# A change to a kernel

A Trainium2 kernel in Tile for eight cores. Each change is traced through the code before it is run; then its result is given, and at the end why.

## The inputs

From the reference program:

~~~python
D_MODEL = 1024
BATCH = 1
SEQ = 256
DEPTH = 1
N_META = 16
LEAD = 128
N_PAD = LEAD - N_META
M_HEADS = 4
M_HEAD_DIM = D_MODEL // M_HEADS
M_INNER = M_HEADS * M_HEAD_DIM
CONV_W = 4
CHUNK = 64
F_BIAS_LO = 3.0
F_BIAS_HI = 6.0
A_HEADS = 8
A_HEAD_DIM = D_MODEL // (2 * A_HEADS)
A_VDIM = 2 * A_HEAD_DIM
A_INNER = A_HEADS * A_VDIM
Q_BLOCK = 128
N_EXPERTS = 16
N_GROUPS = 4
EXPERTS_PER_GROUP = N_EXPERTS // N_GROUPS
TOP_K = 2
D_EXPERT = D_MODEL
DN_ALPHA = (2 * DEPTH) ** 0.25
DN_BETA = (8 * DEPTH) ** -0.25
LN_EPS = 1e-5
NEG = -1e30
SPLITS = (M_INNER, M_INNER, M_HEADS, M_HEADS, A_INNER, A_INNER, A_INNER, D_MODEL, D_MODEL)
D_IN = 7176
kernel_name = 'hybrid_mlstm_diffattn_groupmoe_block'
~~~

The reference program's inputs, by name, type and shape, before any split over the cores:

~~~text
x: bfloat16 [1, 256, 1024]
meta_tokens: bfloat16 [16, 1024]
ln_in_g: bfloat16 [1024]
ln_in_b: bfloat16 [1024]
w_in: bfloat16 [1, 1024, 7176]
conv_w: bfloat16 [1, 4, 1024]
conv_b: bfloat16 [1, 1024]
wq_m: bfloat16 [1, 4, 256, 256]
wk_m: bfloat16 [1, 4, 256, 256]
wv_m: bfloat16 [1, 4, 256, 256]
b_i: bfloat16 [1, 4]
b_f: bfloat16 [1, 4]
m_norm_g: bfloat16 [1, 1024]
lam_q1: bfloat16 [1, 64]
lam_k1: bfloat16 [1, 64]
lam_q2: bfloat16 [1, 64]
lam_k2: bfloat16 [1, 64]
a_norm_g: bfloat16 [1, 128]
w_branch_m: bfloat16 [1, 1024, 1024]
w_branch_a: bfloat16 [1, 1024, 1024]
w_out: bfloat16 [1, 1024, 1024]
ln1_g: bfloat16 [1, 1024]
ln1_b: bfloat16 [1, 1024]
ln2_g: bfloat16 [1, 1024]
ln2_b: bfloat16 [1, 1024]
w_router: bfloat16 [1024, 16]
router_bias: bfloat16 [16]
w_gate_e: bfloat16 [1, 16, 1024, 1024]
w_up_e: bfloat16 [1, 16, 1024, 1024]
w_down_e: bfloat16 [1, 16, 1024, 1024]
~~~

## The kernel

This version passes the check below.

~~~python
import concourse.bass as bass
from concourse import mybir
BF, H, F = mybir.dt.bfloat16, mybir.dt.float16, mybir.dt.float32
AF = mybir.ActivationFunctionType
OP = mybir.AluOpType
AX = mybir.AxisListType
CORES = ("core_a", "core_b", "hbm")
HEADS = ("core_a", "core_b")
G8 = [list(range(8))]
ALPHA = 2.0 ** 0.25
EPS = 1e-5
CAP = 64
LAM0 = 0.8 - 0.6
NEG = -1e30
DEPTH = 4
HOLD = {16: "ya", 17: "ym", 22: "part", 28: "h1", 30: "wt"}
def input_shard_spec():
    return {
        "conv_w": (None, None, HEADS),
        "conv_b": (None, HEADS),
        "wq_m": (None, HEADS, None, None),
        "wk_m": (None, HEADS, None, None),
        "wv_m": (None, HEADS, None, None),
        "b_i": (None, HEADS),
        "b_f": (None, HEADS),
        "m_norm_g": (None, HEADS),
        "w_branch_m": (None, None, CORES),
        "w_branch_a": (None, None, CORES),
        "w_out": (None, CORES, None),
        "w_gate_e": (None, CORES, None, None),
        "w_up_e": (None, CORES, None, None),
        "w_down_e": (None, CORES, None, None),
    }
def kernel(tc, ins, outs):
    nc = tc.nc
    pid = nc.partition_id()
    V, S, T, P, Y = nc.vector, nc.scalar, nc.tensor, nc.gpsimd, nc.sync
    TOK = ((0, 0, 16), (1, 16, 128), (2, 144, 128))
    with tc.sbuf_pool(name="sb", bufs=1) as sb, tc.psum_pool(name="ps", bufs=8) as ps, tc.manual_schedule():
        def bank(name, dt=F):
            return ps.tile([128, 512] if dt == F else [128, 1024], dt, name=name, tag="bank")
        def tl(name, shape, dt=F, tag=None):
            return sb.tile([128, *shape], dt, name=name, tag=tag or name)
        def warm(n, width=128):
            wb = bank("wb")
            for _ in range(n):
                T.matmul(wb[:, :width], lhsT=ones16[:, :128], rhs=ones16[:, :width], start=True, stop=True)
        sync = mybir.DependencyInfo(mybir.DependencyClass.Sync, mybir.DependencyReason.DATA)
        def after(inst, dep):
            tc.add_manual_dep(inst.ins, dep.ins.name, sync, reason="load order")
        win = ins["w_in"][0]
        def wload(name, n, start):
            t = tl(name, [8, n], BF, tag=name)
            Y.dma_start(out=t[:], in_=win[:, bass.ds(start, n)].rearrange("(k p) n -> p k n", p=128))
            return t
        ones16 = tl("ones16", [272], H)
        V.memset(ones16[:], 1.0)
        prow = sb.tile([16, 128], BF, name="prow")
        prow2 = sb.tile([16, 128], BF, name="prow2")
        V.memset(prow2[:], 0.0)
        xt = tl("xt", [2, 1024], BF, tag="xt")
        x3 = ins["x"][0].rearrange("(t p) d -> p t d", p=128)
        for c in range(2):
            Y.dma_start(out=xt[:, 0, c * 512 : c * 512 + 512], in_=x3[:, 0, c * 512 : c * 512 + 512])
        Y.dma_start(out=xt[:, 1], in_=x3[:, 1])
        S.preload_act_table_set("natural_log_exp_and_others")
        xme = tl("xme", [128], BF)
        S.dma_start(out=xme[:], in_=ins["meta_tokens"].rearrange("i (k d) -> (i k) d", k=8))
        S.dma_start(out=prow[0:8], in_=ins["ln_in_g"][:].rearrange("(k p) -> k p", p=128))
        S.dma_start(out=prow[8:16], in_=ins["ln_in_b"][:].rearrange("(k p) -> k p", p=128))
        I32 = mybir.dt.int32
        iof, io8, io32 = tl("iof", [128], H), tl("io8", [128], H), tl("io32", [128], H)
        pin, pii, pcl = tl("pin", [1], I32), tl("pii", [2], I32), tl("pcl", [3])
        kw = dict(allow_small_or_imprecise_dtypes=True)
        P.iota(pin[:], [[0, 1]], base=0, channel_multiplier=1)
        P.iota(iof[:], [[1, 128]], base=0, channel_multiplier=0, **kw)
        P.iota(io8[:], [[1, 16], [0, 8]], base=0, channel_multiplier=0, **kw)
        P.iota(io32[:], [[0, 4], [1, 32]], base=0, channel_multiplier=0, **kw)
        io4 = sb.tile([4, 128], H, name="io4")
        P.iota(io4[:], [[1, 4], [0, 32]], base=0, channel_multiplier=0, **kw)
        V.tensor_scalar(pii[:, 0:1], pin[:], 3, None, OP.logical_shift_right)
        V.tensor_scalar(pii[:, 1:2], pin[:], 31, None, OP.bitwise_and)
        V.tensor_copy(out=pcl[:, 0:1], in_=pin[:])
        V.tensor_copy(out=pcl[:, 1:3], in_=pii[:])
        id16t, tri = tl("id16", [128], H), tl("tri", [272], H)
        id16 = id16t[:]
        V.tensor_scalar(id16, iof[:], pcl[:, 0:1], None, OP.is_equal)
        a48s = tl("a48s", [256])
        V.tensor_scalar(a48s[:, 128:256], io8[:], pcl[:, 1:2], 0.125, OP.is_equal, OP.mult)
        idb = tl("idb", [128], BF)
        V.tensor_copy(out=idb[:], in_=id16)
        m3 = tl("m3", [384], BF)
        maskt = tl("maskt", [128], BF)
        maskd = maskt[:]
        iota1 = tl("iota1", [CAP], H)
        sel4 = sb.tile([4, 128], BF, name="sel4")
        bif = sb.tile([1, 2], BF, name="bif")
        P.dma_start(out=bif[:, 0:1], in_=ins["b_i"][:, :])
        P.dma_start(out=bif[:, 1:2], in_=ins["b_f"][:, :])
        P.dma_start(out=prow2[0:8], in_=ins["conv_w"][0].rearrange("t (j p) -> (t j) p", p=128))
        P.dma_start(out=prow2[10:11], in_=ins["a_norm_g"][:, :])
        head, half = pid // 2, pid % 2
        wxm = wload("wxm", 256, head * 256)
        w8 = tl("w8", [8, 8], BF)
        Y.dma_start(out=w8[:], in_=win[:, 2048:2056].rearrange("(k p) n -> p k n", p=128))
        wva = tl("wva", [8, 130], BF)
        Y.dma_start(
            out=wva[:, :, 0:128],
            in_=win[:, bass.ds(pid * 128 + 4104, 128)].rearrange("(k p) n -> p k n", p=128),
        )
        wka = wload("wka", 128, pid * 128 + 3080)
        wqa = wload("wqa", 128, pid * 128 + 2056)
        def hload(name):
            t = tl(name, [2, 256], BF)
            Y.dma_start(out=t[:], in_=ins[name][0, 0].rearrange("(i p) e -> p i e", p=128))
            return t
        wk, wq, wv = hload("wk_m"), hload("wq_m"), hload("wv_m")
        wo = wload("wo", 256, head * 256 + 1024)
        wga = wload("wga", 128, pid * 128 + 5128)
        wgb = wload("wgb", 128, pid * 128 + 6152)
        wba = tl("wba", [8, 128], BF)
        Y.dma_start(out=wba[:], in_=ins["w_branch_a"][0].rearrange("(p k) n -> p k n", p=128))
        wbm = tl("wbm", [8, 128], BF)
        Y.dma_start(out=wbm[:].rearrange("p (m j) n -> p m (j n)", j=2), in_=ins["w_branch_m"][0].rearrange("(m p j) n -> p m (j n)", p=128, j=2))
        wout = tl("wout", [1024], BF)
        chunks = [Y.dma_start(out=wout[:], in_=ins["w_out"][0])]
        we = {nm: [tl(f"{nm}{e}", [8, 1024], BF) for e in range(2)] for nm in ("w_gate_e", "w_up_e", "w_down_e")}
        held = {}
        def chunk(out, in_):
            d = Y.dma_start(out=out, in_=in_)
            n = len(chunks)
            if n in HOLD:
                held[HOLD[n]] = d
            if len(chunks) >= DEPTH:
                after(d, chunks[-DEPTH])
            chunks.append(d)
        for e in range(2):
            for nm in ("w_gate_e", "w_up_e"):
                for k in range(8):
                    chunk(we[nm][e][:, k], ins[nm][0, e, k * 128 : k * 128 + 128])
        for c0, n in ((0, 512), (512, 256), (768, 256)):
            ks = 1024 // n
            for k in range(0, 8, ks):
                for e in range(2):
                    chunk(
                        we["w_down_e"][e][:, k : k + ks, c0 : c0 + n],
                        ins["w_down_e"][0, e, k * 128 : (k + ks) * 128, c0 : c0 + n].rearrange(
                            "(k p) n -> p k n", p=128
                        ),
                    )
        epst = tl("epst", [1])
        V.memset(epst[:], EPS)
        epsr = sb.tile([1, 131], F, name="epsr")
        V.memset(epsr[:, 0:128], 1.0)
        V.memset(epsr[:, 128:129], 0.0)
        V.memset(epsr[:, 129:130], EPS)
        V.memset(epsr[:, 130:131], 0.0)
        mh = tl("mh", [4])
        V.memset(mh[:], -0.5)
        zer = tl("zer", [272])
        zt = tl("zt", [3, 2])
        V.memset(zt[:], 0.0)
        nb2 = tl("nb2", [3, 2])
        V.memset(nb2[:], 0.0)
        xm = tl("xm", [2, 275], H)
        V.memset(xm[:, :, 0:3], 0.0)
        vm = tl("vm", [3, 257], H)
        V.memset(vm[:, :, 256:257], 1.0)
        sel = tl("sel", [1024], BF)
        def prsqrt(out, var, n, scale=1.0):
            ve = tl(out.tensor.name + "_ve", [4])
            V.tensor_scalar(ve[:, :n], var, scale, EPS, OP.mult, OP.add)
            P.tensor_tensor(out, ve[:, :n], mh[:, :n], OP.pow)
        def arsqrt(out, var):
            S.activation(out, var, AF.Ln, bias=epst[:])
            S.activation(out, out, AF.Exp, scale=-0.5)
        cbrow = sb.tile([1, 256], BF, name="cbrow")
        ea = tl("ea", [8, 256], H, tag="ea")
        em = tl("em", [8, 256], H, tag="em")
        comb = tl("comb", [2, 16])
        xn = tl("xn", [2, 1024], H, tag="xn")
        xnm = tl("xnm", [128], H)
        st = tl("st", [2, 6])
        mv = tl("mv", [2])
        rs0 = tl("rs0", [1])
        warm(38)
        for c in range(2):
            V.bn_stats(st[:, c], xt[:, 0, c * 512 : c * 512 + 512])
        V.bn_aggr(mv[:], st[:].rearrange("p c s -> p (c s)"))
        prsqrt(rs0[:], mv[:, 1:2], 1)
        P.dma_start(out=cbrow[:], in_=ins["conv_b"][:, :])
        mgb, mgc = tl("mgb", [2], BF), tl("mgc", [2])
        P.dma_start(out=mgb[:], in_=ins["m_norm_g"][0].rearrange("(p j) -> p j", j=2))
        lamt = sb.tile([1, 4, 64], BF, name="lamt")
        for n, nm in enumerate(["lam_q1", "lam_k1", "lam_q2", "lam_k2"]):
            P.dma_start(out=lamt[:, n], in_=ins[nm][:, :])
        sx = tl("sx", [2])
        V.tensor_scalar(em[:, 0:4].rearrange("p a b -> p (a b)"), xt[:, 1], 1.0, 0.0, OP.mult, OP.add, accum_out=sx[:, 0:1])
        S.activation(xn[:, 1], xt[:, 1], AF.Square, accum_out=sx[:, 1:2])
        ms6, ms2 = tl("ms6", [6]), tl("ms2", [2])
        V.bn_stats(ms6[:], xme[:])
        pps = bank("pps", H)
        ppsb = pps[:].bitcast(BF)
        T.transpose(ppsb[:, :16], prow[:], idb[:16, :16])
        pcol = tl("pcol", [32])
        V.tensor_scalar(xn[:, 0], xt[:, 0], mv[:, 0:1], rs0[:], OP.subtract, OP.mult)
        m1x, nv1, rs1, mrs = tl("m1x", [2]), tl("nv1", [1]), tl("rs1", [1]), tl("mrs", [1])
        V.tensor_scalar(m1x[:], sx[:], 1.0 / 1024, None, OP.mult)
        V.scalar_tensor_tensor(nv1[:], m1x[:, 0:1], m1x[:, 0:1], m1x[:, 1:2], OP.mult, OP.subtract)
        V.tensor_copy(out=pcol[:, 0:16], in_=ppsb[:, :16])
        V.bn_aggr(ms2[:], ms6[:])
        V.scalar_tensor_tensor(ms2[:, 1:2], ms2[:, 0:1], ms2[:, 0:1], ms2[:, 1:2], OP.mult, OP.add)
        tps = [[bank(f"tp{k}", H) for k in range(4)], [bank(f"tq{k}", H) for k in range(2)]]
        hT = tl("hT", [8, 272], H)
        def hslot(k, t):
            n = 4 if t else 2
            return tps[t][k // n][:, (k % n) * 128 : (k % n) * 128 + 128]
        def evac(eng, k, t):
            dst = hT[:, k, 16 + t * 128 : 144 + t * 128]
            if eng is S:
                S.activation(dst, hslot(k, t), AF.Identity, bias=pcol[:, 8 + k : 9 + k], scale=pcol[:, k : k + 1])
            else:
                V.tensor_scalar(dst, hslot(k, t), pcol[:, k : k + 1], pcol[:, 8 + k : 9 + k], OP.mult, OP.add)
        for k in (0, 4, 1, 5, 2, 6, 3, 7):
            T.transpose(hslot(k, 0), xn[:, 0, k * 128 : k * 128 + 128], id16)
        mp = bank("mp")
        T.matmul(mp[:, :2], lhsT=a48s[:, 128:256], rhs=ms2[:], start=True, stop=True)
        warm(20)
        T.transpose(ppsb[:, 16:32], prow2[:], idb[:16, :16])
        S.activation(rs1[:], nv1[:], AF.Ln, bias=epst[:], scale=-1.0)
        S.activation(rs1[:], rs1[:], AF.Exp, scale=-0.5)
        evac(V, 0, 0)
        V.tensor_scalar(xn[:, 1], xt[:, 1], m1x[:, 0:1], rs1[:], OP.subtract, OP.mult)
        evac(V, 1, 0)
        mm2, mvv = tl("mm2", [2]), tl("mvv", [1])
        V.tensor_copy(out=mm2[:], in_=mp[:, :2])
        V.scalar_tensor_tensor(mvv[:], mm2[:, 0:1], mm2[:, 0:1], mm2[:, 1:2], OP.mult, OP.subtract)
        for k in (2, 3):
            evac(V, k, 0)
        for k in (4, 5):
            evac(S, k, 0)
        S.activation(mrs[:], mvv[:], AF.Ln, bias=epst[:], scale=-1.0)
        S.activation(mrs[:], mrs[:], AF.Exp, scale=-0.5)
        V.tensor_scalar(xnm[:], xme[:], mm2[:, 0:1], mrs[:], OP.subtract, OP.mult)
        for k in (6, 7):
            evac(S, k, 0)
        for k in (4, 5, 6, 7, 0, 1, 2, 3):
            T.transpose(hslot(k, 1), xn[:, 1, k * 128 : k * 128 + 128], id16)
        warm(6)
        mt = bank("mt", H)
        T.transpose(mt[:, :128], xnm[:], id16)
        warm(18)
        for k in (0, 1, 2, 3):
            evac(V, k, 1)
        for k in (4, 5, 6, 7):
            evac(S, k, 1)
        mtv = mt[:, :128].rearrange("p (i k) -> p k i", k=8)
        hm = tl("hm", [8, 16])
        V.tensor_tensor(hm[:], mtv, pcol[:, 0:8].unsqueeze(2).to_broadcast([128, 8, 16]), OP.mult)
        V.tensor_tensor(hT[:, :, 0:16], hm[:], pcol[:, 8:16].unsqueeze(2).to_broadcast([128, 8, 16]), OP.add)
        cc1 = tc.collective(replica_groups=G8, shared_outs=[ea[:].rearrange("p k f -> p (k f)"), em[:]], sems=2)
        cc = cc1.__enter__()
        V.tensor_copy(
            out=wva[:, :, 128:130],
            in_=w8[:].rearrange("p k (g h) -> p k g h", g=2)[:, :, :, bass.ds(head, 1)].rearrange("p k g h -> p k (g h)"),
        )
        P.tensor_copy(out=mgc[:], in_=mgb[:])
        hTo = tl("hTo", [8, 128], H)
        P.tensor_copy(out=hTo[:], in_=hT[:, :, bass.ds(half * 128 + 16, 128)])
        wr = tl("wr", [8, 16], BF)
        P.dma_start(out=wr[:].rearrange("p (k j) n -> p k (j n)", j=2), in_=ins["w_router"][:, :].rearrange("(k p j) n -> p k (j n)", p=128, j=2))
        rb = sb.tile([32, 16], BF, name="rb")
        P.dma_start(out=rb[:], in_=ins["router_bias"][:].unsqueeze(0).to_broadcast([32, 16]))
        lnrow = sb.tile([4, 4, 256], BF, name="lnrow")
        for n, nm in enumerate(["ln1_g", "ln1_b", "ln2_g", "ln2_b"]):
            src = ins[nm]
            src = src[:] if len(src.shape) == 1 else src[0]
            P.dma_start(out=lnrow[:, n], in_=src.rearrange("(q f) -> q f", q=4))
        P.memset(sel[:], 0.0)
        P.tensor_scalar(a48s[:, 0:128], io32[:], pcl[:, 2:3], 0.25, OP.is_equal, OP.mult)
        P.tensor_scalar(iota1[:], iof[:, :CAP], 1.0, None, OP.add)
        lnp = tl("lnp", [4, 256], BF, tag="wo")
        s4a = tl("s4a", [8, 256], H, tag="xt")
        tok = tl("tok", [2, 1024], H, tag="xn")
        xps = []
        for j in range(2):
            xp = bank("xp")
            for k in range(8):
                T.matmul(xp[:, :272], lhsT=wxm[:, k, j * 128 : j * 128 + 128], rhs=hT[:, k], start=k == 0, stop=k == 7)
            (V.tensor_copy if j else S.copy)(out=xm[:, j, 3:275], in_=xp[:, :272])
        bb = bank("bb")
        bifb = tl("bifb", [2])
        T.matmul(bb[:, 0:2], lhsT=ones16[0:1, :128], rhs=bif[:], start=True, stop=True)
        V.tensor_copy(out=bifb[:], in_=bb[:, 0:2])
        va = tl("va", [3, 128], H)
        for t, o, n in TOK:
            vp = bank("vp")
            for k in range(8):
                T.matmul(vp[:n, :130], lhsT=hT[:, k, o : o + n], rhs=wva[:, k], start=k == 0, stop=k == 7)
            V.tensor_tensor(zt[:n, t], vp[:n, 128:130], bifb[:n], OP.add)
            if t == 0:
                V.memset(zer[:], 0.0)
                V.tensor_scalar(tri[:, 0:128], iof[:], pcl[:, 0:1], None, OP.is_ge)
                V.memset(tri[:, 128:272], 1.0)
            if t == 1:
                V.tensor_scalar(maskd, iof[:], pcl[:, 0:1], NEG, OP.is_gt, OP.mult)
                V.memset(m3[:, 0:128], NEG)
                V.tensor_scalar(m3[:, 128:256], iof[:], pcl[:, 0:1], NEG, OP.is_lt, OP.mult)
                V.memset(m3[:, 256:384], 0.0)
            if t == 2:
                zabs, zmin = tl("zabs", [3]), tl("zmin", [3])
                V.scalar_tensor_tensor(zabs[:], zt[:, :, 1], -1.0, zt[:, :, 1], OP.mult, OP.min)
                V.tensor_scalar(zmin[:], zt[:, :, 1], 0.0, None, OP.min)
                ez, lz = tl("ez", [3]), tl("lz", [3])
                S.activation(ez[:], zabs[:], AF.Exp)
                S.activation(lz[:], ez[:], AF.Ln, bias=1.0)
            S.copy(out=va[:n, t], in_=vp[:n, :128])
        gates = tl("gates", [2, 3])
        V.tensor_copy(out=gates[:, 0], in_=zt[:, :, 0])
        V.tensor_tensor(gates[:, 1], lz[:], zmin[:], OP.subtract)
        ghl = tl("ghl", [2, 2, 3], H)
        V.tensor_copy(out=ghl[:, 0], in_=gates[:])
        V.tensor_tensor(ghl[:, 1], gates[:], ghl[:, 0], OP.subtract)
        S.preload_act_table_set("exp_and_others")
        kap = bank("kap")
        for k in range(8):
            T.matmul(kap[:, :272], lhsT=wka[:, k], rhs=hT[:, k], start=k == 0, stop=k == 7)
        qaT = tl("qaT", [256], H)
        kaT = tl("kaT", [272], H)
        V.tensor_copy(out=kaT[:], in_=kap[:, :272])
        lp, lsum = sb.tile([1, 2, 64], F, name="lp"), sb.tile([1, 2], F, name="lsum")
        lex, nl1, nlam = sb.tile([1, 2], F, name="lex"), sb.tile([1, 1], F, name="nl1"), tl("nlam", [1])
        for z in range(2):
            V.tensor_tensor_reduce(lp[:, z], lamt[:, 2 * z], lamt[:, 2 * z + 1], 1.0, 0.0, OP.mult, OP.add, lsum[:, z : z + 1])
        S.activation(lex[:], lsum[:], AF.Exp)
        V.scalar_tensor_tensor(nl1[:], lex[:, 1:2], -LAM0, lex[:, 0:1], OP.add, OP.subtract)
        V.tensor_copy(out=pcol[:, 16:32], in_=ppsb[:, 16:32])
        dw = tl("dw", [8, 128], BF)
        for n in range(8):
            V.tensor_scalar(dw[:, n], idb[:], pcol[:, 16 + n : 17 + n], None, OP.mult)
        qap = bank("qap")
        for k in range(8):
            T.matmul(qap[:, :256], lhsT=wqa[:, k], rhs=hT[:, k, 16:272], start=k == 0, stop=k == 7)
        S.mul(qaT[:], qap[:, :256], 0.125)
        gbc = bank("gbc")
        gcol = bank("gcol")
        first = True
        for t, o, n in TOK:
            for z in range(2):
                T.matmul(
                    gbc[:, o:272], lhsT=ghl[:n, z, 1, t : t + 1].to_broadcast([n, 128]), rhs=tri[:n, 0 : 272 - o],
                    start=first, stop=False, skip_group_check=True,
                )
                first = False
                T.matmul(
                    gbc[:, o : o + n], lhsT=ghl[:n, z, 0, t : t + 1].to_broadcast([n, 128]), rhs=id16[:n, :n],
                    start=False, stop=t == 2 and z == 1, skip_group_check=True,
                )
        for t, o, n in TOK:
            for t2, o2, n2 in TOK[: t + 1]:
                lt = tri[:n2, 0:n] if t2 == t else tri[:n2, 128 : 128 + n]
                T.matmul(gcol[:n, 2 * t : 2 * t + 2], lhsT=lt, rhs=ghl[:n2, :, 1, t2], start=t2 == 0, stop=t2 == t)
        xc = tl("xc", [2, 272], H)
        cps = []
        def conv(j):
            cp = bank("cp")
            for tap in range(4):
                T.matmul(cp[:, :272], lhsT=dw[:, tap * 2 + j], rhs=xm[:, j, tap : tap + 272], start=tap == 0, stop=False)
            T.matmul(cp[:, :272], lhsT=cbrow[:, j * 128 : j * 128 + 128], rhs=ones16[0:1, :], start=False, stop=True)
            th = tl(f"th{j}", [272])
            S.activation(th[:], cp[:, :272], AF.Tanh, scale=0.5)
            cps.append((cp, th))
        def silu(j):
            cp, th = cps[j]
            V.scalar_tensor_tensor(xc[:, j], th[:], 1.0, cp[:, :272], OP.add, OP.mult)
        att, sss = [], []
        def scores(t):
            L = 144 + 128 * t
            nm, ax, sm = tl(f"nm{t}", [2]), tl(f"ax{t}", [2, 272], H), tl(f"sm{t}", [2])
            for z in range(2):
                s_ = bank("s_")
                T.matmul(
                    s_[:, :L], lhsT=qaT[z * 64 : z * 64 + 64, t * 128 : t * 128 + 128], rhs=kaT[z * 64 : z * 64 + 64, :L],
                    start=True, stop=False, skip_group_check=True,
                )
                T.matmul(s_[:, L - 128 : L], lhsT=idb[:], rhs=maskd, start=False, stop=True, skip_group_check=True)
                V.tensor_reduce(nm[:, z : z + 1], s_[:, :L], AX.X, OP.max, negate=True)
                sss.append(s_)
            att.append((ax, sm, nm))
        def exps(t):
            L = 144 + 128 * t
            ax, sm, nm = att[t]
            for z in range(2):
                S.activation(ax[:, z, :L], sss[2 * t + z][:, :L], AF.Exp, bias=nm[:, z : z + 1], accum_out=sm[:, z : z + 1])
        nbc = tl("nbc", [272])
        V.tensor_tensor_scan(nbc[:], gbc[:, :272], zer[:], 0.0, OP.max, OP.add)
        ET = tl("ET", [3, 128])
        nlp = bank("nlp")
        T.matmul(nlp[:, 0:1], lhsT=epsr[:, 0:128], rhs=nl1[:], start=True, stop=True)
        scores(0)
        V.tensor_copy(out=nlam[:], in_=nlp[:, 0:1])
        V.tensor_copy(out=nb2[:16, 0], in_=gcol[:16, 0:2])
        V.tensor_copy(out=nb2[:, 1:3].rearrange("p a b -> p (a b)"), in_=gcol[:, 2:6])
        nB = tl("nB", [3])
        V.tensor_tensor(nB[:], nb2[:, :, 0], nb2[:, :, 1], OP.add)
        Gc = tl("Gc", [3])
        V.tensor_tensor(Gc[:], nB[:], gates[:, 0], OP.add)
        nown = tl("nown", [128])
        V.tensor_copy(out=nown[:], in_=nbc[:, bass.ds(half * 128 + 16, 128)])
        earg = tl("earg", [2, 128])
        V.tensor_tensor(
            earg[:],
            m3[:, bass.ds(half * 128, 256)].rearrange("p (a b) -> p a b", a=2),
            nown[:].unsqueeze(1).to_broadcast([128, 2, 128]),
            OP.subtract,
        )
        V.tensor_scalar(sel4[:], io4[:], pcl[:4, 0:1], None, OP.is_equal)
        conv(0)
        exps(0)
        conv(1)
        silu(0)
        S.activation(ET[:16, 0], nown[:16], AF.Exp, bias=Gc[:16, 0:1], scale=-1.0)
        S.activation(ET[:, 1], earg[:, 1], AF.Exp, bias=Gc[:, 1:2])
        S.activation(ET[:, 2], earg[:, 0], AF.Exp, bias=Gc[:, 2:3])
        silu(1)
        xco = tl("xco", [2, 128], H)
        V.tensor_copy(out=xco[:], in_=xc[:, :, bass.ds(half * 128 + 16, 128)])
        scores(1)
        kT = tl("kT", [2, 272], H)
        qT = tl("qT", [2, 128], H)
        qp = bank("qp")
        kps = []
        for j in range(2):
            kp = bank("kp")
            for i in range(2):
                T.matmul(kp[:, :272], lhsT=wk[:, i, j * 128 : j * 128 + 128], rhs=xc[:, i], start=i == 0, stop=i == 1)
            kps.append(kp)
        for j in range(2):
            for i in range(2):
                T.matmul(
                    qp[:, j * 128 : j * 128 + 128], lhsT=wq[:, i, j * 128 : j * 128 + 128], rhs=xco[:, i],
                    start=i == 0, stop=i == 1,
                )
        S.mul(kT[:, 0], kps[0][:, :272], 0.5 / 16)
        S.mul(kT[:, 1], kps[1][:, :272], 0.5 / 16)
        V.tensor_scalar(qT[:].rearrange("p a b -> p (a b)"), qp[:, :256], 0.5, None, OP.mult)
        exps(1)
        junk, ncol, nBo, emn = tl("junk", [128]), tl("ncol", [1]), tl("nBo", [1]), tl("emn", [1])
        dgs = []
        def diag(t):
            rc = tl(f"rc{t}", [2])
            V.reciprocal(rc[:], att[t][1][:])
            dg = tl(f"dg{t}", [2, 128], H)
            V.tensor_scalar(dg[:, 0], id16, rc[:, 0:1], None, OP.mult)
            V.tensor_scalar(dg[:, 1], id16, rc[:, 1:2], nlam[:], OP.mult, OP.mult)
            dgs.append(dg)
        ats = []
        def weights_t(t):
            at = tl(f"at{t}", [3, 128], H)
            ap_, am_ = bank("ap"), bank("am")
            for kt, o, n in TOK[: t + 2]:
                for z in range(2):
                    dst = ap_[:, kt * 128 - 128 : kt * 128] if kt else am_[:16, :128]
                    T.matmul(
                        dst, lhsT=att[t][0][:, z, o : o + n], rhs=dgs[t][:, z],
                        start=z == 0, stop=z == 1,
                    )
            V.tensor_copy(out=at[:16, 0], in_=am_[:16, 0:128])
            S.copy(out=at[:, 1 : t + 2].rearrange("p a b -> p (a b)"), in_=ap_[:, : 128 * (t + 1)])
            ats.append(at)
        oa, osq, orow = tl("oa", [128]), tl("osq", [2]), tl("orow", [2, 128], H)
        ops = []
        def attend(t):
            o_ = bank("o_")
            for kt, o, n in TOK[: t + 2]:
                T.matmul(o_[:, :128], lhsT=ats[t][:n, kt], rhs=va[:n, kt], start=kt == 0, stop=kt == t + 1)
            S.activation(oa[:], o_[:, :128], AF.Square, accum_out=osq[:, t : t + 1])
            V.tensor_copy(out=orow[:, t], in_=o_[:, :128])
            if t:
                ors = tl("ors", [2])
                prsqrt(ors[:], osq[:], 2, scale=1.0 / 128)
                ops.extend([ors[:, 0:1], ors[:, 1:2]])
        vps = []
        for t, o, n in TOK:
            vp = bank("vmp")
            for i in range(2):
                T.matmul(vp[:n, :256], lhsT=xm[:, i, 3 + o : 3 + o + n], rhs=wv[:, i], start=i == 0, stop=i == 1)
            vps.append(vp)
        sp = bank("sp")
        for t, o, n in TOK:
            for j in range(2):
                T.matmul(sp[:n, t * 128 : t * 128 + 128], lhsT=kT[:, j, o : o + n], rhs=qT[:, j], start=j == 0, stop=j == 1)
        diag(0)
        for t, o, n in TOK:
            (V.tensor_copy if t == 1 else S.copy)(out=vm[:n, t, :256], in_=vps[t][:n, :256])
        diag(1)
        WT = tl("WT", [3, 128], H)
        V.tensor_tensor(WT[:16, 0], sp[:16, 0:128], ET[:16, 0], OP.mult)
        V.tensor_tensor(WT[:, 1:3].rearrange("p a b -> p (a b)"), sp[:, 128:384], ET[:, 1:3].rearrange("p a b -> p (a b)"), OP.mult)
        weights_t(0)
        weights_t(1)
        V.tensor_tensor_reduce(junk[:], nown[:], id16, 1.0, 0.0, OP.mult, OP.add, ncol[:])
        V.tensor_copy(out=nBo[:], in_=nB[:, bass.ds(half + 1, 1)])
        np_ = bank("num")
        for t, o, n in TOK:
            T.matmul(np_[:, :257], lhsT=WT[:n, t], rhs=vm[:n, t], start=t == 0, stop=t == 2)
        u, ust, umv, dn, urs = tl("u", [256]), tl("ust", [6]), tl("umv", [2]), tl("dn", [1]), tl("urs", [1])
        V.tensor_copy(out=dn[:], in_=np_[:, 256:257])
        V.scalar_tensor_tensor(dn[:], dn[:], -1.0, dn[:], OP.mult, OP.max)
        attend(0)
        S.activation(emn[:], ncol[:], AF.Exp, bias=nBo[:], scale=-1.0)
        attend(1)
        op_ = bank("op")
        for k in range(8):
            T.matmul(op_[:, :256], lhsT=hTo[:, k], rhs=wo[:, k], start=k == 0, stop=k == 7)
        to = tl("to", [256])
        S.activation(to[:], op_[:, :256], AF.Tanh, scale=0.5)
        tg = tl("tg", [2, 256])
        def gate_mm(w):
            gp = bank("gp")
            for k in range(8):
                T.matmul(gp[:, :256], lhsT=w[:, k], rhs=hT[:, k, 16:272], start=k == 0, stop=k == 7)
            return gp
        def gate_act(z, gp):
            S.activation(tg[:, z], gp[:, :256], AF.Tanh, scale=0.5)
        yaT = tl("yaT", [256], H)
        ytp = [bank("yap"), bank("yap")]
        dgo = tl("dgo", [2, 128], H)
        gpb = gate_mm(wgb)
        V.tensor_scalar(dn[:], dn[:], emn[:], 2.0 * EPS**0.5, OP.max, OP.mult)
        V.scalar_tensor_tensor(u[:], to[:], 1.0, np_[:, :256], OP.add, OP.mult)
        for t in range(2):
            V.tensor_scalar(dgo[:, t], id16, ops[t], 1.0 - LAM0, OP.mult, OP.mult)
            T.matmul(ytp[t][:, :128], lhsT=orow[:, t], rhs=dgo[:, t], start=True, stop=True)
        V.bn_stats(ust[:], u[:])
        V.tensor_scalar(yaT[:, 0:128], ytp[0][:, :128], pcol[:, 26:27], None, OP.mult)
        after(held["ya"], S.mul(yaT[:, 128:256], ytp[1][:, :128], pcol[:, 26:27]))
        V.bn_aggr(umv[:], ust[:])
        V.scalar_tensor_tensor(dn[:], dn[:], dn[:], umv[:, 1:2], OP.mult, OP.add)
        gate_act(1, gpb)
        gate_act(0, gate_mm(wga))
        eaf = ea[:].rearrange("p k f -> p (k f)")
        inc = cc.remote_dma_broadcast_einops(
            eaf, yaT[:], remote_sem=cc.sems[0], repeat="R (i u) f -> S (R i) (u f)", sizes=dict(i=16, u=8)
        )
        cc.wait_inc(cc.sems[0], inc, acquire=[eaf])
        P.tensor_tensor(urs[:], dn[:], mh[:, 0:1], OP.pow)
        warm(2, 256)
        for n in range(2):
            lnb = bank("lnb")
            T.matmul(
                lnb[:], lhsT=sel4[:], rhs=lnrow[:, 2 * n : 2 * n + 2].rearrange("p a b -> p (a b)"), start=True, stop=True
            )
            S.copy(out=lnp[:, 2 * n : 2 * n + 2].rearrange("p a b -> p (a b)"), in_=lnb[:])
        ym = tl("ym", [256], H)
        V.tensor_scalar(ym[:], u[:], umv[:, 0:1], urs[:], OP.subtract, OP.mult)
        ymT = tl("ymT", [256], H)
        tp = bank("ymp", H)
        for j in range(2):
            T.transpose(tp[:, j * 128 : j * 128 + 128], ym[:, j::2], id16)
        for j in range(2):
            ymt_op = V.tensor_scalar(
                ymT[:, j * 128 : j * 128 + 128], tp[:, j * 128 : j * 128 + 128], mgc[:, j : j + 1], None, OP.mult
            )
        after(held["ym"], ymt_op)
        inc = cc.remote_dma_broadcast_einops(em[:], ymT[:], remote_sem=cc.sems[1], repeat="R p f -> S p R f")
        cc.wait_inc(cc.sems[1], inc, acquire=[em[:]])
        cc1.__exit__(None, None, None)
        V.tensor_copy(out=sel[:, bass.ds(pid * 128, 128)], in_=idb[:])
        hc = tl("hc", [256], H)
        V.tensor_scalar(hc[:], hT[:, bass.ds(pid, 1), 16:272].rearrange("p a b -> p (a b)"), 2.0 * ALPHA, None, OP.mult)
        pa = bank("pa")
        for k in range(8):
            T.matmul(pa[:, :256], lhsT=wba[:, k], rhs=ea[:, k], start=k == 0, stop=k == 7)
        m2 = tl("m2", [256])
        V.scalar_tensor_tensor(m2[:], tg[:, 1], 1.0, pa[:, :256], OP.add, OP.mult)
        wps = []
        for t in range(2):
            for c in range(2):
                wp = bank("wp")
                T.matmul(wp[:], lhsT=hc[:, t * 128 : t * 128 + 128], rhs=sel[:, c * 512 : c * 512 + 512], start=True, stop=False)
                wps.append(wp)
        pms = [bank("pm"), bank("pm")]
        for t in range(2):
            for k in range(8):
                m, j = k // 2, k % 2
                T.matmul(
                    pms[t][:, :128], lhsT=wbm[:, k], rhs=em[:, 2 * m + t, j * 128 : j * 128 + 128], start=k == 0, stop=k == 7
                )
        m1 = tl("m1", [256])
        mg = tl("mg", [256], H)
        part = tl("part", [2, 1024], H, tag="part")
        cc2 = tc.collective(replica_groups=G8, shared_outs=[s4a[:]], sems=1)
        cc = cc2.__enter__()
        tss = [slice(0, 128), slice(128, 256)]
        for t, ts in enumerate(tss):
            V.scalar_tensor_tensor(m1[:, ts], tg[:, 0, ts], 1.0, pms[t][:, :128], OP.add, OP.mult)
            V.tensor_tensor(mg[:, ts], m1[:, ts], m2[:, ts], OP.add)
        for c in range(2):
            cs = slice(c * 512, c * 512 + 512)
            for t, ts in enumerate(tss):
                wp = wps[t * 2 + c]
                T.matmul(wp[:], lhsT=mg[:, ts], rhs=wout[:, cs], start=False, stop=True)
                if t:
                    part_op = S.mul(part[:, t, cs], wp[:], 0.5)
                else:
                    V.tensor_scalar(part[:, t, cs], wp[:], 0.5, None, OP.mult)
        after(held["part"], part_op)
        def a2a(dst, src, q, sem):
            return cc.remote_dma_broadcast_einops(
                dst[q * 32 : q * 32 + 32], src[:, :, q * 256 : q * 256 + 256], remote_sem=sem,
                rearrange="R (S i) t f -> S (t i) R f", sizes=dict(S=8, i=16),
            )
        def agt(dst, src, q, sem):
            return cc.remote_dma_broadcast_einops(
                dst[:, :, q * 256 : q * 256 + 256], src[q * 32 : q * 32 + 32], remote_sem=sem,
                repeat="R (t i) f -> S (R i) t f", sizes=dict(i=16, t=2),
            )
        inc = sum(a2a(s4a, part, n, cc.sems[0]) for n in range(4))
        cc.wait_inc(cc.sems[0], inc, acquire=[s4a[:]])
        cc2.__exit__(None, None, None)
        warm(16, 256)
        def ln4(r, g, b, nm, outs_):
            q = bank(nm + "q")
            T.matmul(q[:, :3], lhsT=epsr[:, 0:128], rhs=epsr[:, 128:131], start=True, stop=False)
            s6, m2_ = tl(nm + "s6", [6]), tl(nm + "m2", [3])
            V.bn_stats(s6[:], r)
            V.bn_aggr(m2_[:, 0:2], s6[:])
            V.tensor_scalar(m2_[:, 2:3], m2_[:, 0:1], -1.0, None, OP.mult)
            V.scalar_tensor_tensor(m2_[:, 1:2], m2_[:, 0:1], m2_[:, 0:1], m2_[:, 1:2], OP.mult, OP.add)
            warm(4, 256)
            T.matmul(q[:, :3], lhsT=a48s[:, 0:128], rhs=m2_[:], start=False, stop=True)
            ve, r4 = tl(nm + "ve", [1]), tl(nm + "r4", [1])
            V.tensor_scalar(ve[:], q[:, 2:3], q[:, 0:1], q[:, 1:2], OP.mult, OP.add)
            P.tensor_tensor(r4[:], ve[:], mh[:, 0:1], OP.pow)
            y = tl(nm + "y", [256])
            V.scalar_tensor_tensor(y[:], r, q[:, 0:1], g, OP.subtract, OP.mult)
            for o in outs_:
                last = V.scalar_tensor_tensor(o, y[:], r4[:], b, OP.mult, OP.add)
            return last
        cc3 = tc.collective(replica_groups=G8, shared_outs=[tok[:].rearrange("p t d -> p (t d)"), comb[:]], sems=2)
        cc = cc3.__enter__()
        sa = bank("sa")
        for r in range(8):
            T.matmul(sa[:, :256], lhsT=id16, rhs=s4a[:, r], start=r == 0, stop=r == 7)
        h1h = tl("h1h", [256], H)
        after(held["h1"], ln4(sa[:, :256], lnp[:, 0], lnp[:, 1], "l1", [h1h[:]]))
        inc = sum(agt(tok, h1h, n, cc.sems[0]) for n in range(4))
        cc.wait_inc(cc.sems[0], inc, acquire=[tok[:].rearrange("p t d -> p (t d)")])
        warm(8, 256)
        h1T = tl("h1T", [2, 128], H)
        hp = bank("h1p", H)
        for f in range(2):
            T.transpose(hp[:, f * 128 : f * 128 + 128], h1h[:, f::2], id16)
        V.tensor_copy(out=h1T[:].rearrange("p a b -> p (a b)"), in_=hp[:, :256])
        lgb = bank("lgp")
        lgp = lgb[:32, :16]
        for k in range(8):
            T.matmul(lgp, lhsT=h1T[:, k % 2, (k // 2) * 32 : (k // 2) * 32 + 32], rhs=wr[:, k], start=k == 0, stop=k == 7)
        warm(20, 256)
        def small(nm, *shape):
            return sb.tile([32, *shape], F, name=nm)
        mx = small("mx", 1)
        V.tensor_reduce(mx[:], lgp, AX.X, OP.max, negate=True)
        ex, sme = small("ex", 16), small("sme", 1)
        S.activation(ex[:], lgp, AF.Exp, bias=mx[:], accum_out=sme[:])
        rsel = small("rsel", 16)
        V.scalar_tensor_tensor(rsel[:], rb[:], sme[:], ex[:], OP.mult, OP.add)
        top, top2, gs, ing = small("top", 8), small("top2", 8), small("gs", 4), small("ing", 4)
        V.max(top[:], rsel[:])
        V.tensor_reduce(gs[:], rsel[:].rearrange("p (g e) -> p g e", e=4), AX.X, OP.max)
        V.tensor_scalar(ing[:], gs[:], top[:, 0:1], NEG, OP.is_lt, OP.mult)
        V.tensor_tensor(
            rsel[:].rearrange("p (g e) -> p g e", e=4), rsel[:].rearrange("p (g e) -> p g e", e=4),
            ing[:].unsqueeze(2).to_broadcast([32, 4, 4]), OP.add,
        )
        V.max(top2[:], rsel[:])
        wt, ws, cm = small("wt", 16), small("ws", 1), small("cm", 16)
        after(held["wt"], V.scalar_tensor_tensor(wt[:], rsel[:], top2[:, 1:2], ex[:], OP.is_ge, OP.mult, accum_out=ws[:]))
        V.reciprocal(ws[:], ws[:])
        V.tensor_scalar(cm[:], wt[:], ws[:], None, OP.mult)
        inc = cc.remote_dma_broadcast_einops(
            comb[:], cm[:], remote_sem=cc.sems[1], repeat="R (t i) d -> S (R i) t d", sizes=dict(t=2, i=16)
        )
        cc.wait_inc(cc.sems[1], inc, acquire=[comb[:]])
        cc3.__exit__(None, None, None)
        S.preload_act_table_set("silu_and_others")
        mk = tl("mk", [2, 2], H)
        V.tensor_scalar(mk[:], comb[:, :, bass.ds(pid * 2, 2)], 0.0, None, OP.is_gt)
        cown = tl("cown", [2, 2])
        V.tensor_copy(out=cown[:], in_=comb[:, :, bass.ds(pid * 2, 2)])
        pp = bank("pp")
        T.matmul(pp[:, 0:2], lhsT=tri[:, :128], rhs=mk[:, 0], start=True, stop=True)
        T.matmul(pp[:, 2:4], lhsT=ones16[:, :128], rhs=mk[:, 0], start=True, stop=False)
        T.matmul(pp[:, 2:4], lhsT=tri[:, :128], rhs=mk[:, 1], start=False, stop=True)
        T.matmul(pp[:, 4:6], lhsT=ones16[:, :128], rhs=mk[:, 0], start=True, stop=False)
        T.matmul(pp[:, 4:6], lhsT=ones16[:, :128], rhs=mk[:, 1], start=False, stop=True)
        warm(5, 256)
        mk4 = tl("mk4", [4])
        V.tensor_copy(out=mk4[:], in_=mk[:].rearrange("p t e -> p (t e)"))
        oh = tl("oh", [2, 2, CAP], H)
        pw = tl("pw", [2, 2, CAP], H)
        for t in range(2):
            for e in range(2):
                n = 2 * t + e
                V.tensor_scalar(oh[:, t, e], iota1[:], pp[:, n : n + 1], mk4[:, n : n + 1], OP.is_equal, OP.mult)
        xg = tl("xg", [8, 128], H, tag="wga")
        def gather(xg, oh):
            for g in range(4):
                xp = bank("xgp")
                for k2 in range(2):
                    k = g * 2 + k2
                    for t in range(2):
                        T.matmul(
                            xp[:, k2 * 128 : k2 * 128 + 128], lhsT=tok[:, t, k * 128 : k * 128 + 128],
                            rhs=oh[:, t].rearrange("p a b -> p (a b)"), start=t == 0, stop=t == 1,
                        )
                (V.tensor_copy if g % 2 else S.copy)(
                    out=xg[:, g * 2 : g * 2 + 2].rearrange("p a b -> p (a b)"), in_=xp[:, :256]
                )
        gather(xg, oh)
        pos2 = tl("pos2", [4])
        cnt = sb.tile([1, 1], mybir.dt.int32, name="cnt")
        V.tensor_tensor(pos2[:], pp[:, :4], mk4[:], OP.mult)
        V.tensor_reduce(cnt[:], pp[0:1, 4:6], AX.X, OP.max)
        for t in range(2):
            for e in range(2):
                V.tensor_scalar(pw[:, t, e], oh[:, t, e], cown[:, t, e : e + 1], None, OP.mult)
        ah1 = tl("ah1", [256], H)
        V.tensor_scalar(ah1[:], h1h[:], ALPHA, None, OP.mult)
        hx = tl("hx", [2, 8, CAP], H, tag="wqa")
        pwT = tl("pwT", [256], H)
        def transpose_pw(pwT, pw):
            tp = bank("pwp", H)
            for t in range(2):
                T.transpose(tp[:, t * 128 : t * 128 + 128], pw[:, t].rearrange("p a b -> p (a b)"), id16)
            V.tensor_copy(out=pwT[:], in_=tp[:, :256])
        def gate_up(hx, xg, e, mid=None):
            gp = bank("gp_")
            ups = [bank("up_"), bank("up_")]
            for k in range(8):
                for j in range(8):
                    T.matmul(
                        gp[:, j * CAP : j * CAP + CAP], lhsT=we["w_gate_e"][e][:, k, j * 128 : j * 128 + 128],
                        rhs=xg[:, k, e * CAP : e * CAP + CAP],
                        start=k == 0 and j == 0, stop=k == 7 and j == 7, skip_group_check=True,
                    )
            for z in range(2):
                for k in range(8):
                    for j in range(4):
                        T.matmul(
                            ups[z][:, j * CAP : j * CAP + CAP],
                            lhsT=we["w_up_e"][e][:, k, (z * 4 + j) * 128 : (z * 4 + j) * 128 + 128],
                            rhs=xg[:, k, e * CAP : e * CAP + CAP],
                            start=k == 0 and j == 0, stop=k == 7 and j == 3, skip_group_check=True,
                        )
                if z == 0 and mid:
                    mid()
            sg = tl(f"sg{e}", [512], F, tag="sg")
            S.activation(sg[:], gp[:], AF.Silu)
            hf = hx[:, e].rearrange("p a b -> p (a b)")
            for z in range(2):
                V.tensor_tensor(hf[:, z * 256 : z * 256 + 256], sg[:, z * 256 : z * 256 + 256], ups[z][:, :256], OP.mult)
        gate_up(hx, xg, 0, lambda: transpose_pw(pwT, pw))
        gate_up(hx, xg, 1)
        ovf = tl("ovf", [2, 1024], H, tag="wxm")
        P.memset(ovf[:].rearrange("p t d -> p (t d)"), 0.0)
        oh2, pw2 = tl("oh2", [2, 2, CAP], H, tag="wk_m"), tl("pw2", [2, 2, CAP], H, tag="wq_m")
        xg2, hx2, pwT2 = tl("xg2", [8, 128], H, tag="wka"), tl("hx2", [2, 8, CAP], H, tag="wva"), tl("pwT2", [256], H, tag="wv_m")
        hrow = tl("hrow", [512], H, tag="kT")
        sg2 = tl("sg2", [512], F, tag="sg")
        def more():
            with tc.If(many > CAP), tc.For_i(1, (many + CAP - 1) // CAP):
                V.tensor_scalar(pos2[:], pos2[:], float(-CAP), None, OP.add)
                for t in range(2):
                    for e in range(2):
                        V.tensor_scalar(oh2[:, t, e], iota1[:], pos2[:, 2 * t + e : 2 * t + e + 1], None, OP.is_equal)
                        V.tensor_scalar(pw2[:, t, e], oh2[:, t, e], cown[:, t, e : e + 1], None, OP.mult)
                gather(xg2, oh2)
                transpose_pw(pwT2, pw2)
                for f in range(2):
                    fs = slice(f * 512, f * 512 + 512)
                    pg, pu = bank("pg"), bank("pu")
                    for pt, nm in ((pg, "w_gate_e"), (pu, "w_up_e")):
                        for k in range(8):
                            for e in range(2):
                                T.matmul(
                                    pt[e * CAP : e * CAP + CAP, :], lhsT=xg2[:, k, e * CAP : e * CAP + CAP],
                                    rhs=we[nm][e][:, k, fs], start=k == 0, stop=k == 7,
                                )
                    S.activation(sg2[:], pg[:], AF.Silu)
                    V.tensor_tensor(hrow[:], sg2[:], pu[:], OP.mult)
                    tp = bank("hxp", H)
                    for j in range(4):
                        T.transpose(tp[:, j * 128 : j * 128 + 128], hrow[:, j * 128 : j * 128 + 128], id16)
                    V.tensor_copy(
                        out=hx2[:, :, f * 4 : f * 4 + 4],
                        in_=tp[:, :512].rearrange("p (j e s) -> p e j s", j=4, e=2),
                    )
                for c in range(2):
                    yp2 = bank("yp2")
                    for j in range(8):
                        for e in range(2):
                            T.matmul(
                                yp2[e * CAP : e * CAP + CAP, :], lhsT=hx2[:, e, j],
                                rhs=we["w_down_e"][e][:, j, c * 512 : c * 512 + 512], start=j == 0, stop=j == 7,
                            )
                    S.copy(out=hrow[:], in_=yp2[:])
                    for t in range(2):
                        wp = bank("wp3")
                        T.matmul(wp[:], lhsT=pwT2[:, t * 128 : t * 128 + 128], rhs=hrow[:], start=True, stop=True)
                        V.tensor_tensor(ovf[:, t, c * 512 : c * 512 + 512], ovf[:, t, c * 512 : c * 512 + 512], wp[:], OP.add)
        ye = tl("ye", [1024], H, tag="wgb")
        part2 = tl("part2", [2, 1024], H, tag="part")
        s4b = tl("s4b", [8, 256], H, tag="ea")
        cc4 = tc.collective(replica_groups=G8, shared_outs=[s4b[:]], sems=1)
        cc = cc4.__enter__()
        pieces = [slice(0, 512), slice(512, 768), slice(768, 1024)]
        yps = [bank("yp") for _ in pieces]
        both = [(j, e) for j in range(8) for e in range(2)]
        skew = [(n - 3 * e, e) for n in range(11) for e in (1, 0) if 0 <= n - 3 * e < 8]
        def down(c, js):
            n = pieces[c].stop - pieces[c].start
            for j, e in js:
                T.matmul(
                    yps[c][e * CAP : e * CAP + CAP, :n], lhsT=hx[:, e, j],
                    rhs=we["w_down_e"][e][:, j, pieces[c]], start=j == 0, stop=j == 7,
                )
            if (7, 1) in js:
                S.copy(out=ye[:, pieces[c]], in_=yps[c][:, :n])
        def scatter(c):
            cs, n = pieces[c], pieces[c].stop - pieces[c].start
            wp = [bank("wp2"), bank("wp2")]
            if c:
                T.matmul(wp[1][:, :n], lhsT=id16, rhs=ovf[:, 1, cs], start=True, stop=False)
            for t in range(2):
                T.matmul(wp[t][:, :n], lhsT=pwT[:, t * 128 : t * 128 + 128], rhs=ye[:, cs], start=t == 0 or c == 0, stop=True)
            V.tensor_tensor(part2[:, 0, cs], wp[0][:, :n], ovf[:, 0, cs], OP.add)
            if c:
                S.copy(out=part2[:, 1, cs], in_=wp[1][:, :n])
            else:
                V.tensor_tensor(part2[:, 1, cs], wp[1][:, :n], ovf[:, 1, cs], OP.add)
        down(0, skew[:9])
        many = nc.values_load(
            cnt[:], min_val=0, max_val=256,
            skip_runtime_bounds_check_because="a count of the 256 tokens",
        )
        down(0, skew[9:])
        more()
        down(1, both)
        scatter(0)
        down(2, both)
        scatter(1)
        scatter(2)
        sb2 = bank("sb2")
        T.matmul(sb2[:, :256], lhsT=id16, rhs=ah1[:], start=True, stop=False)
        inc = sum(a2a(s4b, part2, q, cc.sems[0]) for q in range(4))
        cc.wait_inc(cc.sems[0], inc, acquire=[s4b[:]])
        cc4.__exit__(None, None, None)
        warm(12, 256)
        for r in range(8):
            T.matmul(sb2[:, :256], lhsT=id16, rhs=s4b[:, r], start=False, stop=r == 7)
        res = tl("res", [2, 1024], BF, tag="em")
        cc5 = tc.collective(replica_groups=G8, shared_outs=[res[:].rearrange("p t d -> p (t d)")], sems=2)
        cc = cc5.__enter__()
        fo = tl("fo", [256], BF)
        ln4(sb2[:, :256], lnp[:, 2], lnp[:, 3], "l2", [fo[:]])
        for c in range(2):
            inc = sum(agt(res, fo, q, cc.sems[c]) for q in (2 * c, 2 * c + 1))
            cc.wait_inc(cc.sems[c], inc, acquire=[res[:, :, c * 512 : c * 512 + 512]])
        cc5.__exit__(None, None, None)
        ov = outs[0][0].rearrange("(t p) d -> p t d", p=128)
        for c, eng in ((0, Y), (1, S)):
            eng.dma_start(out=ov[:, :, c * 512 : c * 512 + 512], in_=res[:, :, c * 512 : c * 512 + 512])
~~~

## The check

Each version is built for the chip and then run in the instruction-level simulator with its race detector on. The run must end, and the outputs must be finite and agree with the reference within bounds. A version can fail by a data race, a semaphore race, a deadlock, NaN or inf, wrong values, a read of memory that it has not written, or a refusal by the build. The simulator fills memory that was never written with NaN and refuses most reads of bytes that still belong to an earlier tile. Tile gives a tile its slot at its first write; tiles of one tag take their slots in the order in which the code first writes them, while other ready work may be reordered; a deadlock over slots is found when the kernel is built.

## Change 1, to the kernel above

~~~diff
--- before.py
+++ after.py
@@ -705,9 +705,9 @@
                 n = 2 * t + e
                 V.tensor_scalar(oh[:, t, e], iota1[:], pp[:, n : n + 1], mk4[:, n : n + 1], OP.is_equal, OP.mult)
         xg = tl("xg", [8, 128], H, tag="wga")
-        def gather(xg, oh):
+        def gather(xg, oh, banks=()):
             for g in range(4):
-                xp = bank("xgp")
+                xp = banks[g] if banks else bank("xgp")
                 for k2 in range(2):
                     k = g * 2 + k2
                     for t in range(2):
@@ -730,8 +730,7 @@
         V.tensor_scalar(ah1[:], h1h[:], ALPHA, None, OP.mult)
         hx = tl("hx", [2, 8, CAP], H, tag="wqa")
         pwT = tl("pwT", [256], H)
-        def transpose_pw(pwT, pw):
-            tp = bank("pwp", H)
+        def transpose_pw(pwT, pw, tp):
             for t in range(2):
                 T.transpose(tp[:, t * 128 : t * 128 + 128], pw[:, t].rearrange("p a b -> p (a b)"), id16)
             V.tensor_copy(out=pwT[:], in_=tp[:, :256])
@@ -761,7 +760,7 @@
             hf = hx[:, e].rearrange("p a b -> p (a b)")
             for z in range(2):
                 V.tensor_tensor(hf[:, z * 256 : z * 256 + 256], sg[:, z * 256 : z * 256 + 256], ups[z][:, :256], OP.mult)
-        gate_up(hx, xg, 0, lambda: transpose_pw(pwT, pw))
+        gate_up(hx, xg, 0, lambda: transpose_pw(pwT, pw, bank("pwp", H)))
         gate_up(hx, xg, 1)
         ovf = tl("ovf", [2, 1024], H, tag="wxm")
         P.memset(ovf[:].rearrange("p t d -> p (t d)"), 0.0)
@@ -769,6 +768,8 @@
         xg2, hx2, pwT2 = tl("xg2", [8, 128], H, tag="wka"), tl("hx2", [2, 8, CAP], H, tag="wva"), tl("pwT2", [256], H, tag="wv_m")
         hrow = tl("hrow", [512], H, tag="kT")
         sg2 = tl("sg2", [512], F, tag="sg")
+        yps = [bank("yp") for _ in range(3)]
+        lb = [bank("lb") for _ in range(4)]
         def more():
             with tc.If(many > CAP), tc.For_i(1, (many + CAP - 1) // CAP):
                 V.tensor_scalar(pos2[:], pos2[:], float(-CAP), None, OP.add)
@@ -776,11 +777,11 @@
                     for e in range(2):
                         V.tensor_scalar(oh2[:, t, e], iota1[:], pos2[:, 2 * t + e : 2 * t + e + 1], None, OP.is_equal)
                         V.tensor_scalar(pw2[:, t, e], oh2[:, t, e], cown[:, t, e : e + 1], None, OP.mult)
-                gather(xg2, oh2)
-                transpose_pw(pwT2, pw2)
+                gather(xg2, oh2, lb)
+                transpose_pw(pwT2, pw2, lb[0][:].bitcast(H))
                 for f in range(2):
                     fs = slice(f * 512, f * 512 + 512)
-                    pg, pu = bank("pg"), bank("pu")
+                    pg, pu = lb[1], lb[2]
                     for pt, nm in ((pg, "w_gate_e"), (pu, "w_up_e")):
                         for k in range(8):
                             for e in range(2):
@@ -790,7 +791,7 @@
                                 )
                     S.activation(sg2[:], pg[:], AF.Silu)
                     V.tensor_tensor(hrow[:], sg2[:], pu[:], OP.mult)
-                    tp = bank("hxp", H)
+                    tp = lb[3][:].bitcast(H)
                     for j in range(4):
                         T.transpose(tp[:, j * 128 : j * 128 + 128], hrow[:, j * 128 : j * 128 + 128], id16)
                     V.tensor_copy(
@@ -798,7 +799,7 @@
                         in_=tp[:, :512].rearrange("p (j e s) -> p e j s", j=4, e=2),
                     )
                 for c in range(2):
-                    yp2 = bank("yp2")
+                    yp2 = lb[c]
                     for j in range(8):
                         for e in range(2):
                             T.matmul(
@@ -807,7 +808,7 @@
                             )
                     S.copy(out=hrow[:], in_=yp2[:])
                     for t in range(2):
-                        wp = bank("wp3")
+                        wp = lb[2 + t]
                         T.matmul(wp[:], lhsT=pwT2[:, t * 128 : t * 128 + 128], rhs=hrow[:], start=True, stop=True)
                         V.tensor_tensor(ovf[:, t, c * 512 : c * 512 + 512], ovf[:, t, c * 512 : c * 512 + 512], wp[:], OP.add)
         ye = tl("ye", [1024], H, tag="wgb")
@@ -816,7 +817,6 @@
         cc4 = tc.collective(replica_groups=G8, shared_outs=[s4b[:]], sems=1)
         cc = cc4.__enter__()
         pieces = [slice(0, 512), slice(512, 768), slice(768, 1024)]
-        yps = [bank("yp") for _ in pieces]
         both = [(j, e) for j in range(8) for e in range(2)]
         skew = [(n - 3 * e, e) for n in range(11) for e in (1, 0) if 0 <= n - 3 * e < 8]
         def down(c, js):
@@ -826,8 +826,8 @@
                     yps[c][e * CAP : e * CAP + CAP, :n], lhsT=hx[:, e, j],
                     rhs=we["w_down_e"][e][:, j, pieces[c]], start=j == 0, stop=j == 7,
                 )
-            if (7, 1) in js:
-                S.copy(out=ye[:, pieces[c]], in_=yps[c][:, :n])
+        def ycopy(c):
+            S.copy(out=ye[:, pieces[c]], in_=yps[c][:, : pieces[c].stop - pieces[c].start])
         def scatter(c):
             cs, n = pieces[c], pieces[c].stop - pieces[c].start
             wp = [bank("wp2"), bank("wp2")]
@@ -847,9 +847,12 @@
         )
         down(0, skew[9:])
         more()
+        ycopy(0)
         down(1, both)
+        ycopy(1)
         scatter(0)
         down(2, both)
+        ycopy(2)
         scatter(1)
         scatter(2)
         sb2 = bank("sb2")
~~~

### Trace

1. The diff, hunk by hunk.
 - `gather` gains `banks=()`. With banks given it writes `banks[g]`, else a fresh `bank("xgp")`.
 - `transpose_pw` takes its PSUM target `tp` as an argument. The first use passes `bank("pwp", H)` through the lambda.
 - Seven PSUM tiles of tag "bank" (8 slots) are declared before `more`: `yps` (3) and `lb` (4), each [128,512] fp32.
 - Inside `more`, the xgp, pwp, pg, pu, hxp, yp2 and wp3 tiles become `lb[0..3]`, twice through `.bitcast(H)`.
 - The later `yps` declaration goes. The copy to `ye` leaves `down` and becomes `ycopy(c)`, called after `more()`, `down(1)` and `down(2)`.

2. Names and shapes. `gather(xg, oh)` passes an empty tuple, so it still takes fresh tiles. `gather(xg2, oh2, lb)` runs g = 0..3 against a list of four. `ycopy` reads `pieces` and `yps`, both bound before its first call. The lambda calls `bank("pwp", H)` only when `mid()` runs, which is where the old body called it. These close.

3. Do seven tiles declared at once, plus two `wp2`, exceed eight banks? A slot is taken at the first write, not at the declaration.
 - Before the loop the writes are gp_, up_, up_, pwp, gp_, up_, up_, then `yps[0]`.
 - The loop then first-writes `lb[0]`, `lb[1]`, `lb[2]`, `lb[3]` in gather order. Live at that point: `yps[0]` and four, so 5, once gp_ and the ups are read by the Silu and the multiplies. Those readers are issued earlier and need nothing from the loop.
 - After the loop come `ycopy(0)`, the first write of `yps[1]` in `down(1, both)`, then two `wp2`. Even with `yps[0]` and all of `lb` counted, `yps[1]` is the sixth and the two `wp2` the seventh and eighth.
 - `yps[2]` is next. By then `ycopy(0)` and the loop's last reads are earlier in every queue, so slots return. Nothing holding a slot waits for a later tile, even with slots taken in rotation: `yps[2]` would get the slot of `yps[0]`.
 No cycle.

4. Can a tile declared outside the `If` be first written inside it? `xg2`, `hx2`, `hrow` and `sg2` are declared outside and first written inside `more`, and `sg2` takes over tag "sg" from the earlier `sg` tiles. What is new is that slots of `lb` are used again after the loop, by `wp2` and later tiles. If `lb` were released inside the body, could another tile of the body take its slot and be overwritten on trip 2? The changed body makes no `bank(...)` call, so no other PSUM tile exists there. After the exit, the next owners come after all of `lb`'s accessors. How a release across the block's edge is placed is not printed; the only danger visible in these lines is closed.

5. `lb[0]` by hand, first trip.
 - g=0: eight-column-block work aside, PE writes columns 0..255 in two groups of two matmuls, and `S.copy` reads `xp[:, :256]`.
 - `transpose_pw` then overwrites columns 0..255 as fp16, bytes 0..511, and V copies them to `pwT2`.
 - At c=0 `yp2 = lb[0]` is written with `start=j == 0` for partitions 0..63 and 64..127, 512 columns, and ScalarE reads all of it.
 Each new PE write follows a reader on another engine, S then V. These are overlapping accesses within one tile, so Tile orders them. Would the bitcast hide the overlap? `ppsb = pps[:].bitcast(BF)` shows a bitcast PSUM view written by PE and read by V with only generated waits, though there the element size does not change. Here 512 fp32 columns become 1024 fp16 columns over the same bank; the view covers the same storage, and dependencies are per bank in a tensor. Closed, with the size-changing cast as a remaining doubt.

6. `lb[1]`, `lb[2]`, `lb[3]`.
 - `lb[1]`: g=1 (read by V), pg for f=0 and f=1 (read by the Silu), then yp2 at c=1 (read by S).
 - `lb[3]`: g=3 (read by V), hxp twice (read by V), wp at t=1 twice (read by V).
 At f=1, pg's matmuls must follow the f=0 Silu, pu's must follow the `hrow` multiply, and the transposes must follow the f=0 `hx2` copy. All of these are write-after-read on one tile. Does any reuse destroy data still needed? `xg2` and `pwT2` are in SBUF before f=0, and `hrow` is copied before each wp matmul. No value stays in `lb` past its next overwrite.

7. Written bits. pg and pu interleave e=0 and e=1 in one bank with `start=k == 0`. The two outputs sit in partitions 0..63 and 64..127, different quadrants. The Trainium skill (PSUM) says that a first matmul clears bits over the bank times the quadrants it writes, so e=1's start leaves e=0's sums alone. Each reuse of a bank by matmuls starts with `start=True`, so bits from gather do not leak. The transposes never add. wp has one matmul with `start=True, stop=True`. Correct.

8. Transpose operands. `pw2` and `hrow` are H and the bitcast target is H, as the transpose's uncast output needs. `tp[:, j*128 : ...]` reaches column 511 of 1024, 1 KiB in one 2 KiB bank. Runs are 128 elements starting on 4-byte boundaries, so pairs fall in aligned words. `tp[:, :512].rearrange("p (j e s) -> p e j s", j=4, e=2)` has 512 = 4·2·64. Legal.

9. Later trips. With many = 150, `For_i(1, 3)` makes two trips. Trip 2's gather writes `lb[0]` again after trip 1's S read of yp2 and V reads of wp; the back edge is by default a drain and an all-engine barrier. The writes begin with start, so no stale sum enters. With many ≤ 64 the body is skipped and nothing after it reads `lb`.

10. `ycopy(0)` after the loop. Does anything write `yps[0]` between? Only `down(0, skew[:9])` and `down(0, skew[9:])` write it. skew has 16 pairs, and its last trip n=10 is (7,1), so both halves end before `more()`. The loop writes only `lb`, which holds other slots while `yps[0]` still has a reader ahead. `ycopy(0)` reads 512 columns, all 128 partitions written.

11. `ye` moves its first write past the loop. Its tag "wgb" was last read by the gate matmuls. `scatter(0)` reads `ye[:, 0:512]` after `ycopy(0)`; `scatter(1)` and `scatter(2)` read columns 512..767 and 768..1023 after `ycopy(1)` and `ycopy(2)`. The widths 512, 256 and 256 match the old copies. `ycopy(2)` precedes `scatter(1)`, as the copy in `down(2, both)` did. The old condition `(7, 1) in js` fired once per piece, so the count of three copies holds.

12. Collectives, semaphores and DMAs are untouched. `down(0, skew[:9])` still precedes `values_load`, which is unchanged.

13. Weighing. No fault is certain on any schedule. The riskiest new access is the fp16 transpose into `lb[0][:].bitcast(H)` right after gather's fp32 use; `S.copy` of `xp[:, :256]` and the per-bank dependency on that one tile close it. is replaced: Next is the reuse of `lb`'s slots after the block, closed by the next owners coming after all of `lb`'s accessors. The forecast is a pass, with the remaining doubt on the builder's handling of those two.

Verdict before the run: it passes the check (chance of passing: 81 in 100).

### Result

The version passed the check.

## Why change 1 passed

A near version deadlocked:

~~~text
concourse.bass_interp.DeadlockException: Deadlock detected!
Tile xgp_1448 (needed by I-1406, BassTileConditionalBlock from kernel.py::773) is waiting for a slot of tag 'bank' of pool 'ps' (bufs=8); only 1 of that tag's slots is held (by yp_1380), but this control-flow block can't start until as many are free as its body uses.
If the tiles on a line above must be live at the same time, raise bufs= for their tag or give some of them another tag.
Core 0, ins I-1608, InstTensorCopy from kernel.py::830 deadlocked waiting for instruction I-1406, BassTileConditionalBlock from kernel.py::773 to start in instruction I-1608
[cut]
~~~

From that version to this one (the hunks that bear on the fault; 2 others are left out):

~~~diff
--- before.py
+++ after.py
@@ -706,7 +706,7 @@
                 V.tensor_scalar(oh[:, t, e], iota1[:], pp[:, n : n + 1], mk4[:, n : n + 1], OP.is_equal, OP.mult)
         xg = tl("xg", [8, 128], H, tag="wga")
-        def gather(xg, oh):
+        def gather(xg, oh, banks=()):
             for g in range(4):
-                xp = bank("xgp")
+                xp = banks[g] if banks else bank("xgp")
                 for k2 in range(2):
                     k = g * 2 + k2
@@ -731,6 +731,5 @@
         hx = tl("hx", [2, 8, CAP], H, tag="wqa")
         pwT = tl("pwT", [256], H)
-        def transpose_pw(pwT, pw):
-            tp = bank("pwp", H)
+        def transpose_pw(pwT, pw, tp):
             for t in range(2):
                 T.transpose(tp[:, t * 128 : t * 128 + 128], pw[:, t].rearrange("p a b -> p (a b)"), id16)
@@ -770,4 +769,6 @@
         hrow = tl("hrow", [512], H, tag="kT")
         sg2 = tl("sg2", [512], F, tag="sg")
+        yps = [bank("yp") for _ in range(3)]
+        lb = [bank("lb") for _ in range(4)]
         def more():
             with tc.If(many > CAP), tc.For_i(1, (many + CAP - 1) // CAP):
@@ -777,9 +778,9 @@
                         V.tensor_scalar(oh2[:, t, e], iota1[:], pos2[:, 2 * t + e : 2 * t + e + 1], None, OP.is_equal)
                         V.tensor_scalar(pw2[:, t, e], oh2[:, t, e], cown[:, t, e : e + 1], None, OP.mult)
-                gather(xg2, oh2)
-                transpose_pw(pwT2, pw2)
+                gather(xg2, oh2, lb)
+                transpose_pw(pwT2, pw2, lb[0][:].bitcast(H))
                 for f in range(2):
                     fs = slice(f * 512, f * 512 + 512)
-                    pg, pu = bank("pg"), bank("pu")
+                    pg, pu = lb[1], lb[2]
                     for pt, nm in ((pg, "w_gate_e"), (pu, "w_up_e")):
                         for k in range(8):
@@ -791,5 +792,5 @@
                     S.activation(sg2[:], pg[:], AF.Silu)
                     V.tensor_tensor(hrow[:], sg2[:], pu[:], OP.mult)
-                    tp = bank("hxp", H)
+                    tp = lb[3][:].bitcast(H)
                     for j in range(4):
                         T.transpose(tp[:, j * 128 : j * 128 + 128], hrow[:, j * 128 : j * 128 + 128], id16)
@@ -799,5 +800,5 @@
                     )
                 for c in range(2):
-                    yp2 = bank("yp2")
+                    yp2 = lb[c]
                     for j in range(8):
                         for e in range(2):
@@ -808,5 +809,5 @@
                     S.copy(out=hrow[:], in_=yp2[:])
                     for t in range(2):
-                        wp = bank("wp3")
+                        wp = lb[2 + t]
                         T.matmul(wp[:], lhsT=pwT2[:, t * 128 : t * 128 + 128], rhs=hrow[:], start=True, stop=True)
                         V.tensor_tensor(ovf[:, t, c * 512 : c * 512 + 512], ovf[:, t, c * 512 : c * 512 + 512], wp[:], OP.add)
~~~

The riskiest place is the wait between the moved copy and the `If`/`For_i` block. `ycopy(0)` now stands after `more()`, so `yps[0]` still holds a slot of tag "bank" when the block must start.

The near version kept that order but let its body create its own tiles: 4 `xgp`, `pwp`, two `pg`/`pu` pairs, 2 `hxp`, 2 `yp2` and 4 `wp3`, 17 in all over 8 slots. The message states the rule: the block "can't start until as many are free as its body uses". It names one held slot, `yp_1380`. With 7 free and the block still refused, its body likely needs all 8. The instruction named, I-1608, a tensor copy, is likely `ycopy(0)`: it waits for the block, and the block waits for its slot.

Here `lb = [bank("lb") for _ in range(4)]` stands outside, and the body calls `bank` nowhere, since `gather(xg2, oh2, lb)` and the rest reuse four tiles. Whether the builder then demands none or four slots at entry is not printed; seven are free, so either fits.

The original kernel has the 17-tile body too, but its `if (7, 1) in js` copy ran before `more()`, so `yps[0]` could be given back first.

Reuse inside `lb` is kept right by Tile's ordering of accesses to one tile.

On a chip. No chip run of this version is shown, and a pass in the simulator leaves that open.

The trace in hindsight. The forecast was right. Steps 3 and 4 decided it: four `lb` tiles plus `yps[0]` make 5 of 8, and the body calls `bank` nowhere. Step 3 counted by first writes only and did not ask what a control-flow block must have free before it starts, the rule the near version broke; its count survives under that rule too.

Step 3 is false in "gp_, up_, up_, pwp": `mid()` runs after the `z == 0` matmuls, so the order is gp_, up_, pwp, up_. The slot finding is unaffected.

The pass shows, for the build, that it accepts `lb` tiles first written in the block (step 4) and the size-changing bitcast (step 5). Whether the simulated run entered the body, which needs `many > CAP`, is not printed, so the pass need not have exercised either there.

To carry over. When a PSUM evacuation is moved past a Tile control-flow block, add the slots that other tiles still hold at its entry to those its body uses, and compare the sum with the tag's `bufs`.
